# A change to a kernel

A Trainium2 kernel in raw Bass. Each change is traced through the code before it is run; then its result is given, and at the end why.

## The inputs

From the reference program:

~~~python
D_MODEL = 1024
BATCH = 1
SEQ = 1024
DEPTH = 2
N_META = 16
N_A_LAYERS = DEPTH // 2
N_B_LAYERS = DEPTH - N_A_LAYERS
POOL_WINDOWS = (2, 4, 8, 16)
N_POOL_GROUPS = len(POOL_WINDOWS)
POOL_GROUP_DIM = D_MODEL // N_POOL_GROUPS
HEAD_DIM = 64
N_Q_HEADS = D_MODEL // HEAD_DIM
N_KV_HEADS = max(1, N_Q_HEADS // 8)
GROUP = N_Q_HEADS // N_KV_HEADS
ATTN_DIM = N_Q_HEADS * HEAD_DIM
KV_DIM = N_KV_HEADS * HEAD_DIM
WINDOW = 128
BLOCK = 128
N_BUCKETS = 32
MAX_DISTANCE = 128
D_FF = (((8 * D_MODEL + 2) // 3 + 255) // 256) * 256
EPS = 1e-6
PAD_FRONT = (-N_META) % BLOCK
DEPTH_2 = 1
D_MIX = D_MODEL
D_A = D_MIX // 2
D_B = D_MIX - D_A
HEAD_A = 64
G_A = D_A // HEAD_A
HEAD_B = 64
H_B = D_B // HEAD_B
CHUNK = 128
DECAY_RANK = 64
ICLR_RANK = 64
LN_EPS = 1e-5
GN_EPS = 64e-5
ALPHA = (2 * DEPTH_2) ** 0.25
BETA = (8 * DEPTH_2) ** -0.25
N_COLS_A = 3 * D_A
N_COLS_B = 4 * D_B + DECAY_RANK + ICLR_RANK
N_COLS = N_COLS_A + N_COLS_B
_drawn_inputs = setup_inputs
def setup_inputs(seed=0):
    out = dict(first_inputs(seed))
    for name, value in second_inputs(seed + 1).items():
        if name != "x":
            out[name + "_2"] = value
    return out
def setup_inputs(seed=0):
    import zlib
    import numpy as np
    out = dict(_drawn_inputs(seed))
    spreads = {}
    factors = {'b_k': 24.984,
     'b_q': 3.522,
     'sinks': 8.0,
     'ln_v_g_2': 6.254,
     'ln_v_b_2': 28.554,
     'w_up_2': 4.854,
     'k_k_2': 25.876,
     'gn_g_2': 8.0,
     'gn_b_2': 42.921,
     'ln_b_2': 2.858,
     'b_spatial_2': 3.606}
    for name, (base, spread) in spreads.items():
        noise = np.random.default_rng([zlib.crc32(name.encode()), seed]).standard_normal(out[name].shape)
        drawn = base * np.exp(spread * noise) if base else spread * noise
        out[name] = __import__('jax').numpy.asarray(drawn.astype(out[name].dtype))
    for name, factor in factors.items():
        out[name] = (out[name] * factor).astype(out[name].dtype)
    return out
~~~

## The kernel

This version passes the check below. Parts that the changes do not touch are left out, as marked.

~~~python
import concourse.bass as bass
from concourse import mybir
from contextlib import ExitStack, contextmanager
from itertools import count, groupby
f32 = mybir.dt.float32
f32r = mybir.dt.float32r
ALU = mybir.AluOpType
ACT = mybir.ActivationFunctionType
P = 128
D = 1024
KC = D // P
SEQ = 1024
META = 16
NT = SEQ // P
# ... lines 15 to 79 left out
    same = (s // CHUNK) == (t // CHUNK)
# ... lines 81 to 183 left out
def pool_stage(b, fetch, residual, store, post_gain, pre_gain, bias):
# ... lines 185 to 189 left out
    with b.stage() as ctx:
# ... lines 191 to 209 left out
        s = {n: b.sem(ctx, "pool_" + n) for n in (
            "bands", "weights", "gains", "eps", "wg", "wh", "wl", "sq", "sd", "rs", "bs", "pt", "ph", "pl", "mx",
            "ss1", "sd1", "r1", "xg", "x", "ss2", "sd2", "r2", "xn", "tp", "xh", "xl", "stored")}
# ... lines 213 to 217 left out
        def placed(x, t):
            if t == 0:
                return x.rearrange("p k (i w) -> p k i w", i=2)[:, :, :, 0:META // 2]
            at = P * (t - 1) + (META // 2 if t <= 4 else META)
            return x[:, :, at:at + P]
# ... lines 223 to 230 left out
        with nc.Block() as block:
# ... lines 232 to 313 left out
            def _(dve):
# ... lines 315 to 323 left out
                for k in range(N + 5):
# ... lines 325 to 327 left out
                    if 0 <= t < N:
# ... lines 329 to 333 left out
                        dve.reciprocal(st[0:r, 5, t:t + 1], st[0:r, 4, t:t + 1]).then_inc(s["r1"], 1)
                        dve.wait_ge(s["r1"], t + 1)
# ... lines 336 to 423 left out
class Tail:
    STEPS = 5
    def __init__(self, b, ctx, name, tiles, residual, store, post_gain, pre_gain=None, modulate=None, cols=None,
                 ready=None, junk=None, tp=None, sole=False, loads=2, slots=2, lag_2=2, lag_h=3, lag_l=None):
        self.b, self.tiles, self.residual, self.store = b, tiles, residual, store
# ... lines 429 to 444 left out
        names = [f"rx{i}" for i in range(loads)] + ["gains", "ss1", "sd1", "r1", "xg", "x", "ss2", "sd2", "r2", "xn", "tp", "xf", "xh", "xl", "stored", "kept", "root", "xd"]
# ... lines 446 to 495 left out
    def scalar_kept(self, act, t, i):
        s, st, half = self.s, self.st, slice(512, D)
        self.ready(act, t)
        act.activation(self.junk[:, half], self.b.Y[:, t, half], ACT.Square, accum_out=st[:, 6, t:t + 1]).then_inc(s["kept"], 1)
        act.wait_ge(s["kept"], i + 1)
# ... lines 501 to 507 left out
    def vector_late(self, dve, t, bank, first):
        s, st, Y = self.s, self.st, self.b.Y
        dve.wait_ge(s["sd1"], t + 1)
        dve.reciprocal(st[:, 2, t:t + 1], st[:, 1, t:t + 1]).then_inc(s["r1"], 1)
        dve.wait_ge(s["r1"], t + 1)
# ... lines 513 to 564 left out
    def vector_first(self, dve, t):
# ... lines 566 to 568 left out
        if 0 <= t < self.N:
# ... lines 570 to 572 left out
            dve.reciprocal(st[0:r, 2, t:t + 1], st[0:r, 1, t:t + 1]).then_inc(s["r1"], 1)
            dve.wait_ge(s["r1"], t + 1)
# ... lines 575 to 637 left out
def strassen_ffn(b, fetch, name, layer, off, NS, make_tail, first_gain):
# ... lines 639 to 641 left out
    CUTS = ((0, 256, 256), (256, half, 0)) if off else ((0, half, 0),)
# ... lines 643 to 645 left out
    HQ = HALF_Q
# ... lines 647 to 652 left out
    with b.stage() as ctx:
# ... lines 654 to 680 left out
        def cache(j):
            x, at = (xh_flat, j) if j < in_h else (xl_flat, j - in_h)
            return x[:, 1024 * at:1024 * (at + 1)].rearrange("p (n f) -> p n f", f=512)
        at_z = 1024 * (HQ - in_h)
        z = xl_flat[:, at_z:at_z + 5 * 512].rearrange("p (n f) -> p n f", f=512)
        s = {n: b.sem(ctx, name + n) for n in ("r0", "chi", "clo", "cls", "sv", "sh", "sl", "t", "hi", "lo", "prod", "cp", "c", "g1", "g2", "h", "chain",
                                               "hs", "mt", "first", "zs", "ad", "sum_a", "sum_b", "h2", "l2", "pd", "ev", "acc", "last", "meta", "strips", "msum", "mout")}
# ... lines 688 to 704 left out
        def group(g):
            at = 512 * NS * g + CUTS[0][2]
            return ps[:, :, :].rearrange("p b w -> p (b w)")[:, at:at + half]
# ... lines 708 to 735 left out
        ORDER = ("P2", "P1", "P5", "P6", "P3", "P7", "P4")
        steps = [(p, j) for p in ORDER for j in range(HQ)]
        AHEAD = 3
        def parts(n):
            j, r = steps[n][1], n % R
            return ring_plain[:, r, 0], ring_plain[:, r, 1], cache(j)[:, 0], cache(j)[:, 1], KB[:, j]
        def loads(n):
            p, j = steps[n]
# ... lines 744 to 754 left out
        def sums(n):
            p = steps[n][0]
# ... lines 757 to 760 left out
            }.get(p)
        def sources(n):
            p, j = steps[n]
# ... lines 764 to 773 left out
        for n in range(len(steps)):
# ... lines 775 to 778 left out
        for n in range(len(steps)):
            made.append(made[-1] + (sums(n) is not None))
            split_at.append(split_at[-1] + len(sources(n)))
        LAST = len(steps) - 4
# ... lines 783 to 807 left out
        with nc.Block() as block:
            @block.sync
            def _(sp):
# ... lines 811 to 860 left out
                for k in range(2):
                    sp.dma_start(raw[0][:, 6, 2 * P * k:2 * P * (k + 1)], wgu[:, 0, QUARTER + 2 * P * k:QUARTER + 2 * P * (k + 1)]).then_inc(s_w[0][2] if k else s["r0"], 16)
# ... lines 863 to 887 left out
                def step_loads(n):
                    if n >= R:
                        sp.wait_ge(s["pd"], step_done(n - R))
# ... lines 891 to 928 left out
                for n in range(BEFORE + 3, len(steps)):
# ... lines 930 to 968 left out
            def _(act):
# ... lines 970 to 972 left out
                def classical_high():
# ... lines 974 to 976 left out
                    for k in range(2):
                        if k == 0:
                            act.wait_ge(s["r0"], 16)
# ... lines 980 to 995 left out
                def sum_high(n, at):
                    act.wait_ge(s["sv"], at)
# ... lines 998 to 1047 left out
                def step_high(n):
                    p = steps[n][0]
                    if sums(n):
                        act.wait_ge(s["ad"], made[n + 1])
                    if p == "P7":
                        act.wait_ge(s["sum_a"], steps[n][1] + 1)
                    if p == "P4":
                        act.wait_ge(s["sum_b"], steps[n][1] + 1)
# ... lines 1056 to 1082 left out
                def copies(first, banks, half_rows, feature):
                    for t in range(4):
                        act.wait_ge(s["pd"], tile_done(first, t))
# ... lines 1086 to 1088 left out
                for n in range(BEFORE, len(steps)):
# ... lines 1090 to 1120 left out
                for k in range(6):
                    if k < 4:
                        act.wait_ge(s["pd"], tile_done(LAST, k))
# ... lines 1124 to 1132 left out
            def _(dve):
# ... lines 1134 to 1162 left out
                def combine(out, x, y, op, at):
                    dve.wait_ge(s["sv"], at)
# ... lines 1165 to 1187 left out
                def at(m, par):
# ... lines 1189 to 1203 left out
                def body(i, par, m, wait=True, more=True, pair=True):
# ... lines 1205 to 1207 left out
                    if more:
                        made_sums(o, i + 1, wait, *at(m + par, o))
# ... lines 1210 to 1236 left out
                def feed():
# ... lines 1238 to 1250 left out
                    made_sums(0, 0, False, *at(0, 0))
# ... lines 1252 to 1298 left out
                def add_out(first, banks, half_rows, feature, ev):
                    for t in range(4):
                        y = b.Y[:, FIRST_TILE + 4 * half_rows + t, 512 * feature:512 * (feature + 1)]
                        dve.wait_ge(s["pd"], tile_done(first, t))
                        dve.wait_ge(s["ev"], ev + t + 1)
                        dve.tensor_tensor(y, y, ps[:, banks[t]], ALU.add).then_inc(s["acc"], 1)
                def run():
                    done = {P5_FIRST + AHEAD: (P5_FIRST - 1, bank_a, 0, 0, 0), P7_FIRST + AHEAD: (P7_FIRST - 1, bank_b, 0, 1, 8), P4_FIRST + AHEAD: (P4_FIRST - 1, bank_a, 1, 1, 4)}
                    for n in range(3, len(steps)):
# ... lines 1308 to 1336 left out
                        if n + 1 < len(steps):
                            step_sums(n + 1)
                        step_low(n)
                    for n in sorted(low_at):
                        if n >= len(steps):
# ... lines 1342 to 1356 left out
            def _(pe):
# ... lines 1358 to 1370 left out
                def meta_down(par, strip, first):
                    for x in range(2):
                        at = 32 * (strip + x)
                        mm = pe.matmul(ps[at:at + META, META_BANK], mt[:, par], md[strip // 2][:, 512 * x:512 * (x + 1)], start=first, stop=True, skip_group_check=True)
# ... lines 1375 to 1478 left out
                for n in range(LAST):
                    p, j = steps[n]
# ... lines 1481 to 1485 left out
                    if n == BOTH:
                        for t in range(4):
# ... lines 1488 to 1491 left out
                            mm.then_inc(s["pd"], 2)
# ... lines 1493 to 1495 left out
                    for t in range(4):
                        if j == 0:
                            emptied(p, t)
                        tile(n, t, bank[t], fresh, j == HQ - 1).then_inc(s["pd"], 1)
                    if off and n == 1:
                        meta_pair(N // 2 - 1)
                    if off and n == 7:
                        pe.wait_ge(s["strips"], 4)
                        for y in range(2):
                            if y:
                                pe.wait_ge(s["msum"], 2)
                            for x in range(2):
                                at = slice(32 * x + 64 * y, 32 * x + 64 * y + META)
                                pe.matmul(ps[0:META, bank_a[x]], b.ident[at, at], strips[at], start=(y == 0), stop=(y == 1)).then_inc(s["msum"], 1)
                for t in range(4):
                    for n in range(LAST, len(steps)):
                        if t == 0:
                            pe.wait_ge(s["l2"], split_at[n + 1])
                        mm = tile(n, t, bank_a[t], False, n == len(steps) - 1)
                    mm.then_inc(s["pd"], 1)
# ... lines 1516 to 1533 left out
def project_features(b, fetch, name, chunks, small, evac_act, evac_dve=None, raws=3, guests=(), banks=4, within=False, ready_split=False):
    M = len(chunks)
    units = [(m, n, c0, w) for m in range(M) for n, (c0, w) in enumerate(chunks[m][1])]
    of = [[u for u in range(len(units)) if units[u][0] == m] for m in range(M)]
# ... lines 1538 to 1547 left out
    with b.stage(within) as ctx:
# ... lines 1549 to 1552 left out
        s = {n: b.sem(ctx, name + n) for n in ("r0", "r1", "r2", "small", "gained", "hi", "lo", "unit", "act", "dve")}
# ... lines 1554 to 1684 left out
def project_tokens(b, fetch, name, weights, parts, small, evac, on_act=False, slots=2, raws=3, make_tail=None, order=None, side=None, ready_split=False):
# ... lines 1686 to 1688 left out
    with b.stage() as ctx:
# ... lines 1690 to 1693 left out
        s = {n: b.sem(ctx, name + n) for n in ("r0", "r1", "r2", "k1", "small", "hi", "lo", "left", "unit", "out")}
# ... lines 1695 to 1937 left out
                dve.tensor_scalar(self.w[0][0:1, 512 * c:512 * (c + 1)], self.pm[:, c % 2], 1.0 if c // 2 == 1 else 0.0, None, ALU.add).then_inc(s["row"], 1)
# ... lines 1939 to 2157 left out
class SpatialGate:
    FIRST = 4
    def __init__(self, b, ctx, U, V, G):
# ... lines 2161 to 2169 left out
        self.s = {n: b.sem(ctx, "gmlp_" + n) for n in ("in", "mask", "eps", "sq", "sd", "vn", "mm", "o", "ug", "chain")}
# ... lines 2171 to 2176 left out
    def gpsimd(self, pool):
        s = self.s
        pool.memset(self.eps[:, :], 1e-5).then_inc(s["eps"], 1)
        pool.wait_ge(s["chain"], 3)
# ... lines 2181 to 2184 left out
    def scalar(self, act, c):
        if c == 1:
            act.wait_ge(self.s["eps"], 1)
            act.wait_ge(self.s["chain"], 4)
            act.activation(self.st[:, 3], self.st[:, 2], ACT.Sqrt, bias=self.eps[:, :], scale=1.0 / HD).then_inc(self.s["sd"], 1)
    def vector(self, dve, c, out):
        s, st, U, V = self.s, self.st, self.U, self.V
        grp = lambda x: x.rearrange("p t (g d) -> p (t g) d", d=HD)
        row = lambda x, i: x[:, i].rearrange("p (g o) -> p g o", o=1).broadcast_to([P, NT * GA, HD])
        tiles = lambda x: x[:, :].rearrange("p (o f) -> p o f", o=1).broadcast_to([P, NT, DA])
        if c == 0:
            self.link = link = linker(dve, s["chain"])
# ... lines 2197 to 2219 left out
    def tensor(self, pe, t):
# ... lines 2221 to 2224 left out
        for g in self.HALF.get(t, ()):
# ... lines 2226 to 2237 left out
class GateGuest(Guest):
    ORDER = [16] + list(range(4, 8)) + list(range(0, 4)) + list(range(8, 16))
    def __init__(self, b, ctx, PB, tris, out_a, bonus_out, gate_out):
# ... lines 2241 to 2257 left out
        self.s = {n: b.sem(ctx, "gates_" + n) for n in (
            "in", "kept", "eps", "th", "pair", "rate", "added", "decay", "raw", "sq", "ind", "sd", "rn", "back", "kk", "ab", "part", "key", "rk", "sum", "bv",
# ... lines 2260 to 2276 left out
    def sync(self, sp, m):
        ins, s = self.b.ins, self.s
        if m == 1:
# ... lines 2280 to 2288 left out
            sp.dma_start(self.out_a, self.b.Y[:, 0:4].rearrange("p a (t f) -> p (a t) f", f=DA)).then_inc(s["kept"], 16)
# ... lines 2290 to 2293 left out
        if m == NB:
# ... lines 2295 to 2297 left out
            sp.wait_ge(s["kept"], 16)
# ... lines 2299 to 2304 left out
    def scalar_step(self, act, m):
# ... lines 2306 to 2309 left out
        if 2 <= m < 6:
            c = m - 2
            act.wait_ge(s["in"], 176)
            act.wait_ge(s["kept"], 16)
# ... lines 2314 to 2448 left out
        gates = GateGuest(b, ctx, PB, tris, out_a, bonus_out, gate_out)
        order = gates.ORDER
        started = []
        def evac_act(act, m, n, c0, w, bank, s_dve, u):
            if not started:
                started.append(1)
                act.activation(shifted[:, :, 0:1], mu[:, 0:2].rearrange("p (a o) -> p a o", o=1), ACT.Copy, scale=0.0).then_inc(s_zero, 1)
            if m >= 2:
                act.wait_ge(s_dve, 2 * (m - 1))
            return act.activation(shifted[:, m % 2, 1 + c0:1 + c0 + w], bank, ACT.Copy)
        def evac_dve(dve, m, n, c0, w, bank, s_dve, u):
            if m == 0 and n == 0:
                dve.wait_ge(s_zero, 1)
            now, before = shifted[:, m % 2, 1 + c0:1 + c0 + w], shifted[:, m % 2, c0:c0 + w]
            if u >= 2:
                dve.wait_ge(s_dve, u - 1)
            dve.tensor_tensor(diff[u % 2][:, 0:w], before, now, ALU.subtract).then_inc(s_diff, 1)
            dve.wait_ge(s_diff, 2 * m + n + 1)
            gates.free(dve, m, n)
            return dve.scalar_tensor_tensor(gates.place(m)[:, c0:c0 + w], diff[u % 2][:, 0:w], mu[:, order[m]:order[m] + 1], now, ALU.mult, ALU.add)
        project_features(b, lambda sp: None, "w_in_b_", [(ins["w_in_b_2"][i], SLICES_SEQ, None) for i in order], [(mu[:, :], ins["mu_b_2"])], evac_act, evac_dve, raws=2,
                         guests=(gates,), banks=3, within=True)
class Marks:
    def __init__(self, sem, names):
        self.sem, self.names, self.n = sem, names, 0
    def mark(self, ins, name):
        assert self.names[self.n % len(self.names)] == name, (self.names[self.n % len(self.names)], name)
        self.n += 1
        ins.then_inc(self.sem, 1)
    def wait(self, eng, t, name):
        if t >= 0:
            eng.wait_ge(self.sem, t * len(self.names) + self.names.index(name) + 1)
def recurrence_stage(b, PB, kk, ab, lw, tris, later):
    nc, ins = b.nc, b.ins
    H = CHUNK
    LV = 6
    HL = 2 * (LV - 1)
    r, k, v = (PB[:, 4 * i:4 * i + 4] for i in range(3))
    with b.stage() as ctx:
        cst = b.sb(ctx, "masks", [P, 3 + LV, 2, H])
        trix, eye, triu = (cst[:, i].rearrange("p a t -> p (a t)") for i in (0, 1, 2 + LV))
        lvl = [cst[:, 2 + l].rearrange("p a t -> p (a t)") for l in range(LV)]
        ein = b.sb(ctx, "ein", [P, 4, 4, P])
        ex = PB[:, 16].rearrange("p (a c t) -> p a c t", a=2, c=4)
        T = b.sb(ctx, "tokens_first", [P, 3, 3, DA])
        LT = b.sb(ctx, "LT", [P, 2, 2, 2, P])
        AK = b.sb(ctx, "AK", [P, DA])
        RBK = b.sb(ctx, "RBK", [P, 3, 2, DA])
        XX = b.sb(ctx, "XX", [P, 3, 2, 4, P])
        Uo = b.sb(ctx, "Uo", [P, 2, 2, 2, P])
        mid = b.sb(ctx, "mid", [P, 2, 2, P])
        MV = b.sb(ctx, "MV", [P, DA])
        R = b.sb(ctx, "R", [P, DA])
        SA = b.sb(ctx, "SA", [P, DA])
        S = b.sb(ctx, "S", [P, 4, H])
        Sx = b.sb(ctx, "Sx", [P, 4, H])
        inv = b.ps(ctx, "inv_ps", [P, 2, 2, 512])
        wk = b.ps(ctx, "work_ps", [P, 2, 512])
        ch = b.ps(ctx, "chain_ps", [P, 512])
        yp = b.ps(ctx, "y_ps", [P, 512])
        center = b.sb(ctx, "center", [P, H])
        s_in, s_c, s_cen, s_later = (b.sem(ctx, "rec_" + n) for n in ("in", "const", "center", "later"))
        def marks(name, names):
            return Marks(b.sem(ctx, "rec_" + name), names)
        halves = range(HL)
        pu = marks("pe_cum", ["cum"])
        pa = marks("pe_pre", ["ab", "ab1", "ak", "tx", "tab", "tkv"])
        pp = marks("pe_p", [f"p{h}" for h in halves])
# ... lines 2517 to 2523 stand in the diff
        am = marks("act_mv", ["mv"])
        asa = marks("act_sa", ["sa00", "sa01", "sa10", "sa11"])
        af = marks("act_first", ["abk", "v"])
        ad = marks("act_y", ["y"])
        dk = marks("dve_decayed", ["at", "bt", "kt", "rt"])
        da = marks("dve_pre", ["xm0", "xm", "lt", "rb", "lt1", "ak", "rk"])
        dl = marks("dve_add", [f"a{h}" for h in halves])
        dd = marks("dve_chain", ["r00", "r01", "sx0", "s0", "r10", "r11", "sx1", "s1"])
        po = marks("pool_u", [f"u{l}" for l in range(1, LV)])
        pi = marks("pool_eye", ["eye"])
        def rows(i):
            return slice(H * i, H * (i + 1))
        def at(e, q):
            return rows(q if e == 0 else 1 - q)
        def tok(t):
            return slice(P * t, P * (t + 1))
        def chunk(t, q):
            return slice(P * t + H * q, P * t + H * (q + 1))
        def head(e, c):
            return slice(4 * H * e + H * c, 4 * H * e + H * (c + 1))
        def halves_of(x):
            return x.rearrange("p (e g x) -> p e g x", e=2, g=2)
        def wide(m):
            return m.rearrange("p (o u t) -> p o u t", o=1, u=1).broadcast_to([P, 2, 2, P])
        def turned(t):
            return XX[:, t % 3, :, 1:3]
        def XT(t, e, c, q):
            return XX[at(e, q), t % 3, c // 2, 1 + e, H * (c % 2):H * (c % 2 + 1)]
        def Xi(t, e, c, q):
            return XX[rows(q), t % 3, c // 2, 3 * e, H * (c % 2):H * (c % 2 + 1)]
        def TF(t, i, e, c, q):
            return T[at(e, q), (t - (e == 1 and q == 0)) % 3, i, head(e, c)]
        def parts(i):
            return wk[:, :, :].rearrange("p e (g c i x) -> p i g e c x", g=2, c=2, i=2)[:, i]
        def products(g):
            return inv[:, g].rearrange("p e (s x) -> p (e s) x", s=4)[:, 0:8:5]
        def slot(t, l):
            return (t * (LV - 1) + l - 1) % 2
        with nc.Block() as block:
            @block.sync
            def _(sp):
                src = ins["cst"][:, C_TRIX64:C_END].rearrange("p (l t) -> p l t", t=H)
                for i in range(2):
                    sp.dma_start(cst[:, :, i], src).then_inc(s_in, 16)
                for dst, kept in later:
                    sp.dma_start(dst, kept).then_inc(s_later, 16)
                b.fetch_first(sp, ins["w_out_2"][0:P, 0:512])
                sp.wait_ge(s_later, 16 * len(later))
            @block.gpsimd
            def _(pool):
                pool.memset(S[:, :, :], 0.0).then_inc(s_c, 1)
                pool.wait_ge(s_in, 32)
                pool.tensor_scalar(center[:, :], cst[:, 1, 0], -1.0 / HD, None, ALU.add).then_inc(s_cen, 1)
                def other(t, l):
                    da.wait(pool, t, "lt1")
                    if l >= 3:
                        pp.wait(pool, t, f"p{2 * (l - 3) + 1}")
                    else:
                        pp.wait(pool, t - 1, f"p{2 * (l + LV - 4) + 1}")
                    po.mark(pool.tensor_tensor(Uo[:, slot(t, l)], LT[:, t % 2], wide(lvl[l]), ALU.mult), f"u{l}")
                def start(t):
                    da.wait(pool, t, "xm")
                    pi.mark(pool.tensor_tensor(turned(t), turned(t), wide(eye), ALU.add), "eye")
                    other(t, 1)
                start(0)
                for t in range(NT):
                    for l in range(2, LV):
                        other(t, l)
                    if t + 1 < NT:
                        start(t + 1)
            @block.scalar
            def _(act):
                def exps(t, names):
                    cum = wk[:, :, :].rearrange("p q (c x t) -> p x q c t", c=4, x=2)
                    out = lambda x: x.rearrange("p c (q t) -> p q c t", q=2)
                    for n in names:
                        pu.wait(act, t, "cum")
                        if n == "eex":
                            dk.wait(act, t - 1, "kt")
                            ae.mark(act.activation(out(ex[:, 0]), cum[:, 1], ACT.Exp), n)
                        elif n == "eneg":
                            ae.mark(act.activation(out(ex[:, 1]), cum[:, 0], ACT.Exp, scale=-1.0), n)
                        else:
                            dd.wait(act, t - 4, "s1")
                            ae.mark(act.activation(out(ein[:, t % 4]), cum[:, 0], ACT.Exp), n)
                def inverse_start(t):
                    pa.wait(act, t, "tx")
                    px.wait(act, t - 2, f"x{HL - 1}")
# ... lines 2612 to 2621 stand in the diff
                    pf.wait(act, 0, "first")
                    af.mark(act.activation(T[rows(1), 2, 0:2, 4 * H:8 * H], yp[rows(1), :].rearrange("p (i x) -> p i x", i=2), ACT.Copy), "abk")
                    af.mark(act.activation(T[rows(1), 2, 2, 4 * H:8 * H], ch[rows(1), 0:4 * H], ACT.Copy), "v")
                def middle(t, h):
                    g = h % 2
                    pp.wait(act, t, f"p{h}")
                    if h >= 2:
                        px.wait(act, t, f"x{h - 2}")
                    else:
                        px.wait(act, t - 1, f"x{h + HL - 2}")
# ... lines 2632 to 2643 stand in the diff
                inverse_start(0)
                tokens(0, "tab")
                tokens(0, "tkv")
                first_odd()
                for t in range(NT + 1):
                    more = t + 1 < NT
                    for h in halves:
                        if h == 0 and t + 2 < NT:
# ... lines 2652 to 2657 stand in the diff
                            applied(t - 1, 1)
                        if h == 5 and t < NT:
                            pm.wait(act, t, "mv")
                            dd.wait(act, t - 1, "r11")
                            am.mark(act.activation(MV[:, :], wk[:, 0], ACT.Copy), "mv")
                        if h == 7 and more:
# ... lines 2664 to 2670 stand in the diff
                        if t < NT:
                            middle(t, h)
            @block.vector
            def _(dve):
                def decayed(t, n):
                    if n == "at":
                        ae.wait(dve, t, "eex")
                        dk.mark(dve.tensor_tensor(kk[:, :, tok(t)], kk[:, :, tok(t)], ex[:, 0], ALU.mult), n)
                    elif n == "rt":
                        ae.wait(dve, t, "ein")
                        dk.mark(dve.tensor_tensor(r[:, :, tok(t)], r[:, :, tok(t)], ein[:, t % 4], ALU.mult), n)
                    else:
                        x = ab if n == "bt" else k
                        ae.wait(dve, t, "eneg")
                        dk.mark(dve.tensor_tensor(x[:, :, tok(t)], x[:, :, tok(t)], ex[:, 1], ALU.mult), n)
                def masked(t):
                    pa.wait(dve, t, "ab")
                    pd.wait(dve, t - 3, "sa1")
                    for e in range(2):
                        m = lvl[0].rearrange("p (o c x) -> p o c x", o=1, c=2).broadcast_to([P, 2, 2, H])
# ... lines 2691 to 2697 stand in the diff
                    src = parts(1)[:, :, 0] if e == 0 else wk[:, 1, 0:4 * H].rearrange("p (g c x) -> p g c x", g=2, c=2)
                    da.mark(dve.tensor_tensor(LT[:, t % 2, :, e].rearrange("p g (c x) -> p g c x", c=2), src, m, ALU.mult), n)
                def read(t, i, n):
                    src = wk[:, :, :].rearrange("p e (c i x) -> p i e c x", c=4, i=2)[:, 0]
                    m = cst[:, 2 + LV, 0:1].rearrange("p o (u x) -> p o u x", u=1).broadcast_to([P, 2, 4, H])
                    da.mark(dve.tensor_tensor(RBK[:, t % 3, i].rearrange("p (e c x) -> p e c x", e=2, c=4), src, m, ALU.mult), n)
                def odd(t):
                    pa.wait(dve, t, "ab1")
                    half(t, 1, "lt1")
                def keys(t):
                    pa.wait(dve, t, "ak")
                    pm.wait(dve, t - 1, "mv")
                    src = wk[:, :, :].rearrange("p e (c i x) -> p i e c x", c=4, i=2)[:, 1]
                    m = cst[:, 0, 0:1].rearrange("p o (u x) -> p o u x", u=1).broadcast_to([P, 2, 4, H])
                    da.mark(dve.tensor_tensor(AK[:, :].rearrange("p (e c x) -> p e c x", e=2, c=4), src, m, ALU.mult), "ak")
                    read(t, 1, "rk")
                def added(t, h):
                    g = h % 2
                    px.wait(dve, t, f"x{h}")
                    lo, hi = (1, 3) if h // 2 == LV - 2 else (0, 4)
                    x = XX[:, t % 3, g, lo:hi].rearrange("p s x -> p (s x)")
                    dl.mark(dve.tensor_tensor(x, x, inv[:, g].rearrange("p e x -> p (e x)")[:, P * (1 + lo):P * (1 + hi)], ALU.add), f"a{h}")
                def received(t, q):
                    pd.wait(dve, t, f"r{q}")
                    am.wait(dve, t, "mv")
                    for e in range(2):
                        o, x = at(e, q), slice(4 * H * e, 4 * H * (e + 1))
# ... lines 2725 to 2731 stand in the diff
                    dd.mark(dve.tensor_tensor(S[:, :, :], Sx[:, :, :], d, ALU.mult), f"s{q}")
                dve.wait_ge(s_c, 1)
                for n in ("at", "bt", "kt"):
                    decayed(0, n)
                dve.wait_ge(s_in, 32)
                decayed(0, "rt")
                masked(0)
                odd(0)
                keys(0)
                for n in ("at", "bt", "kt", "rt"):
                    decayed(1, n)
                for t in range(NT + 1):
                    more = t + 1 < NT
                    for h in halves:
                        if h < 2:
                            if t:
                                added(t - 1, HL + h - 2)
                        elif t < NT:
                            added(t, h - 2)
# ... lines 2751 to 2757 stand in the diff
                                stepped(t - 1, 0)
                            if more:
                                masked(t + 1)
                        if h == 4:
                            if t:
                                received(t - 1, 1)
                            if more:
                                odd(t + 1)
                        if h == 6 and t:
                            stepped(t - 1, 1)
                        if h == 6 and more:
                            keys(t + 1)
            @block.tensor
            def _(pe):
                def cum(t):
                    if t == 1:
                        ae.wait(pe, 0, "ein")
                    else:
                        aa.wait(pe, t - 2, "tkv")
                    for c in range(4):
                        for q in range(2):
                            mm = pe.matmul(wk[:, q, P * c:P * (c + 1)], lw[rows(q), t, P * c:P * (c + 1)], tris[rows(q)].rearrange("p a t -> p (a t)"), start=True, stop=True)
                    pu.mark(mm, "cum")
                def both(left, t, e, c, q):
                    pair = PB[rows(e), c:c + 13:12, chunk(t, q)]
                    return pe.matmul(wk[at(e, q), e, 2 * H * c:2 * H * (c + 1)], left[rows(e), c, chunk(t, q)], pair, start=True, stop=True)
                def inner(t):
                    dk.wait(pe, t, "rt")
                    if t + 1 < NT:
                        ae.wait(pe, t + 1, "ein")
                    else:
                        aa.wait(pe, t - 1, "tkv")
                    for c in range(4):
                        for q in range(2):
                            for e in range(2):
                                mm = both(ab, t, e, c, q)
                    pa.mark(mm, "ab")
                def inner_odd(t):
                    da.wait(pe, t, "rb")
                    for c in range(4):
                        for q in range(2):
                            mm = pe.matmul(wk[rows(q), 1, H * c:H * (c + 1)], ab[rows(1), c, chunk(t, q)], kk[rows(1), c, chunk(t, q)], start=True, stop=True)
                    pa.mark(mm, "ab1")
                def keys(t):
                    if t:
                        am.wait(pe, t - 1, "mv")
                    da.wait(pe, t, "lt1")
                    for c in range(4):
                        for q in range(2):
                            for e in range(2):
                                mm = both(k, t, e, c, q)
                    pa.mark(mm, "ak")
                def inverse_start(t):
                    pi.wait(pe, t, "eye")
                    da.wait(pe, t, "rk")
                    for c in range(4):
                        for q in range(2):
                            for e in range(2):
                                o = H * c
                                mm = pe.matmul(wk[rows(q), e, o:o + H], XT(t, e, c, q), cst[at(e, q), 1, 0], start=True, stop=True)
                    pa.mark(mm, "tx")
                def turn(t, srcs, n):
                    aa.wait(pe, t, "xi" if n == "tab" else "tab")
                    dk.wait(pe, min(t + 1, NT - 1), "kt")
                    for c in range(4):
                        for i, src in enumerate(srcs):
                            for e in range(2):
                                x0 = P * t + H * e
# ... lines 2826 to 2832 left out
                    pa.mark(mm, n)
                def turn_first_odd():
# ... lines 2835 to 2837 left out
                    pf.mark(mm, "first")
                def product(t, h):
# ... lines 2840 to 2845 left out
                        dl.wait(pe, t - 1, f"a{h + HL - 2}")
                    for cc in range(2):
                        c, o = 2 * g + cc, slice(H * cc, H * (cc + 1))
                        for q in range(2):
                            for e in range(2):
                                mm = pe.matmul(inv[at(e, q), g, e, P * e + H * cc:P * e + H * (cc + 1)], Uo[rows(q), slot(t, l), g, e, o], Xi(t, e, c, q), start=True, stop=True)
                    pp.mark(mm, f"p{h}")
                def update(t, h):
                    l, g = 1 + h // 2, h % 2
                    al.wait(pe, t, f"m{h}")
                    for cc in range(2):
                        c, o = 2 * g + cc, slice(H * cc, H * (cc + 1))
                        if l < LV - 1:
                            for q in range(2):
                                for e in range(2):
                                    x0 = 0 if e else P
                                    pe.matmul(inv[rows(q), g, e, x0 + H * cc:x0 + H * (cc + 1)], XT(t, e, c, q), mid[at(e, q), g, e, o], start=True, stop=True)
                        for q, e in ((0, 0), (1, 0), (1, 1), (0, 1)):
                            mm = pe.matmul(inv[at(e, q), g, 0, (2 + e) * P + H * cc:(2 + e) * P + H * (cc + 1)], mid[at(e, q), g, e, o], XT(t, e, c, q), start=True, stop=True)
                    px.mark(mm, f"x{h}")
                def values(t):
                    da.wait(pe, t, "ak")
                    aa.wait(pe, t, "tkv")
                    da.wait(pe, min(t + 1, NT - 1), "lt1")
                    if t == 0:
                        af.wait(pe, 0, "v")
                    for c in range(4):
                        for q in range(2):
                            for e in range(2):
                                mm = pe.matmul(wk[at(e, q), 0, head(e, c)], AK[at(e, q), head(e, c)], TF(t, 2, e, c, q), start=True, stop=True)
                    pm.mark(mm, "mv")
                def chain(t, n):
                    q = int(n[-1]) if n[-1] in "01" else 0
                    if n in ("ys0", "ys1"):
                        if q:
                            dd.wait(pe, t, "s0")
                        else:
                            if t == 0:
                                af.wait(pe, 0, "v")
                            ad.wait(pe, t - 1, "y")
                            dd.wait(pe, t - 1, "s1")
                            dk.wait(pe, t, "rt")
                        for c in range(4):
                            for e in range(2):
                                mm = pe.matmul(yp[rows(e), P * c + H * q:P * c + H * (q + 1)], S[rows(e), c], r[rows(e), c, chunk(t, q)],
                                               start=(q == 0 and c == 0), stop=False, skip_group_check=True)
                    elif n in ("r0", "r1"):
                        if q:
                            dd.wait(pe, t, "s0")
                        else:
                            dd.wait(pe, t - 1, "s1")
                        for c in range(4):
                            for e in range(2):
                                mm = pe.matmul(ch[at(e, q), head(e, c)], kk[rows(e), c, chunk(t, q)], S[rows(e), c], start=True, stop=True)
                    elif n in ("sa0", "sa1"):
                        dl.wait(pe, t, f"a{HL - 1}")
                        dd.wait(pe, t, f"r{q}1")
                        for c in range(4):
                            for e in range(2):
                                mm = pe.matmul(ch[at(e, q), head(e, c)], XT(t, e, c, q), R[at(e, q), head(e, c)], start=True, stop=True)
                    elif n in ("st0", "st1"):
                        asa.wait(pe, t, f"sa{q}1")
                        for c in range(4):
                            for i in (1, 0):
                                for e in range(2):
                                    right = TF(t, 2, e, c, q) if i else SA[at(e, q), head(e, c)]
                                    mm = pe.matmul(ch[rows(e), H * c:H * (c + 1)], TF(t, i, e, c, q), right, start=(i == 1), stop=(i == 0))
                    else:
                        da.wait(pe, t, "rk")
                        if q:
                            dd.wait(pe, t, "sx1")
                        else:
                            asa.wait(pe, t, "sa01")
                        for c in range(4):
                            for i in range(2):
                                for e in range(2):
# ... lines 2922 to 2928 stand in the diff
                inner_odd(0)
                keys(0)
                pe.wait_ge(s_in, 32)
                pe.wait_ge(s_c, 1)
                inverse_start(0)
                turn(0, (ab,), "tab")
# ... lines 2935 to 2941 stand in the diff
                        if h == 0 and t + 2 < NT:
                            cum(t + 2)
# ... lines 2944 to 2949 stand in the diff
                            if h == 4:
                                inner_odd(t + 1)
                            if h == 6:
                                keys(t + 1)
                            if h == 7:
                                inverse_start(t + 1)
                            if h == 8:
                                turn(t + 1, (ab,), "tab")
                            if h == 9:
                                turn(t + 1, (k, v), "tkv")
                        if h == 5 and t < NT:
                            values(t)
                        if t < NT:
                            product(t, h)
                        if h:
                            if t < NT:
                                update(t, h - 1)
                        elif t:
                            update(t - 1, HL - 1)
def recurrent_output(b, PB, bv, later, joined, gates):
    nc, ins = b.nc, b.ins
    y, gated = PB[:, 0:4], PB[:, 12:16]
    with b.stage() as ctx:
        ind = b.sb(ctx, "gn_ind", [P, 4, 8])
        back = b.sb(ctx, "gn_back", [8, 4, P])
        eps = b.sb(ctx, "gn_eps", [P, 1])
        cols = b.sb(ctx, "gn_cols", [P, 2, 4])
        sq = b.sb(ctx, "gn_sq", [P, 8, 512])
        sd = b.sb(ctx, "gn_sd", [8, 2, 2, 512])
        pp = b.ps(ctx, "gn_ps", [P, 4, 512])
        s = {n: b.sem(ctx, "gn_" + n) for n in ("in", "eps", "mm", "dve", "act", "sq", "rs", "aff", "sum", "out", "gates", "joined")}
        units = [("var", i) for i in range(2)] + [("back", i) for i in range(8)]
        def emptied(eng, u):
            if units[u][0] == "var":
                eng.wait_ge(s["act"], units[u][1] + 1)
            else:
                eng.wait_ge(s["dve"], units[u][1] + 1)
        def sl(i):
            return i % 4, slice(512 * (i // 4), 512 * (i // 4 + 1))
        with nc.Block() as block:
            @block.sync
            def _(sp):
                sp.dma_start(ind[:, :, :], ins["cst"][:, C_IND:C_BACK].rearrange("p (f h) -> p f h", h=8)).then_inc(s["in"], 16)
                sp.dma_start(back[:, :, :], ins["cst"][0:8, C_BACK:C_TRIX64].rearrange("h (f p) -> h f p", p=P)).then_inc(s["in"], 16)
                sp.dma_start(cols[:, 0], ins["gn_g_2"]).then_inc(s["in"], 16)
                sp.dma_start(cols[:, 1], ins["gn_b_2"]).then_inc(s["in"], 16)
                sp.dma_start(*later).then_inc(s["gates"], 16)
                sp.dma_start(*joined).then_inc(s["joined"], 16)
                sp.wait_ge(s["joined"], 16)
            @block.gpsimd
            def _(pool):
                pool.memset(eps[:, :], 64e-5).then_inc(s["eps"], 1)
                for i in range(8):
                    c, t = sl(i)
                    pool.wait_ge(s["aff"], i + 1)
                    pool.tensor_tensor(y[:, c, t], y[:, c, t], bv[:, c, t], ALU.add).then_inc(s["sum"], 1)
            @block.tensor
            def _(pe):
                pe.wait_ge(s["in"], 64)
                for u, (what, i) in enumerate(units):
                    if u >= 4:
                        emptied(pe, u - 4)
                    if what == "var":
                        for c in range(4):
                            pe.wait_ge(s["sq"], 4 * i + c + 1)
                            mm = pe.matmul(pp[0:8, u % 4], ind[:, c], sq[:, 4 * i + c], start=(c == 0), stop=(c == 3))
                    else:
                        pe.wait_ge(s["rs"], i // 4 + 1)
# ... lines 3018 to 3226 left out
~~~

## The check

Each version is built for the chip and then run in the instruction-level simulator with its race detector on. The run must end, and the outputs must be finite and agree with the reference within bounds. A version can fail by a data race, a semaphore race, a deadlock, NaN or inf, wrong values, a read of memory that it has not written, or a refusal by the build. The simulator fills memory that was never written with NaN and refuses most reads of bytes that still belong to an earlier tile.

## Change 1, to the kernel above

~~~diff
--- before.py
+++ after.py
@@ -2517,7 +2517,8 @@
         px = marks("pe_x", [f"x{h}" for h in halves])
         pm = marks("pe_mv", ["mv"])
         pf = marks("pe_first_odd", ["first"])
-        pd = marks("pe_chain", ["ys0", "r0", "sa0", "st0", "r1", "ys1", "sa1", "y0", "st1", "y1"])
+        pd = marks("pe_chain", ["r0", "sa0", "st0", "r1", "sa1", "st1"])
+        py = marks("pe_y", ["ys0", "ys1", "y0", "y1"])
         ae = marks("act_exps", ["eex", "eneg", "ein"])
         aa = marks("act_pre", ["xi", "tab", "tkv"])
         al = marks("act_mid", [f"m{h}" for h in halves])
@@ -2612,10 +2613,11 @@
                     aa.mark(act.activation(XX[:, t % 3, :, 0:4:3], wk[:, :, 0:4 * H].rearrange("p e (g x) -> p g e x", g=2), ACT.Copy), "xi")
                 def tokens(t, n):
                     pa.wait(act, t, n)
-                    pd.wait(act, t - 2, "y0")
                     if n == "tab":
+                        pd.wait(act, t - 2, "st0")
                         out, src = T[:, t % 3, 0].rearrange("p (e x) -> p e x", e=2), wk[:, :, 0:4 * H]
                     else:
+                        py.wait(act, t - 2, "y0")
                         out, src = T[:, t % 3, 1:3].rearrange("p i (e x) -> p i e x", e=2), wk[:, :, :].rearrange("p e (i x) -> p i e x", i=2)
                     aa.mark(act.activation(out, src, ACT.Copy), n)
                 def first_odd():
@@ -2632,12 +2634,12 @@
                     al.mark(act.activation(mid[:, g], products(g), ACT.Copy), f"m{h}")
                 def applied(t, q):
                     pd.wait(act, t, f"sa{q}")
-                    pd.wait(act, t - 1, "y1")
+                    py.wait(act, t - 1, f"y{q}")
                     for e in range(2):
                         o, x = at(e, q), slice(4 * H * e, 4 * H * (e + 1))
                         asa.mark(act.activation(SA[o, x], ch[o, x], ACT.Copy), f"sa{q}{e}")
                 def kept(t):
-                    pd.wait(act, t, "y1")
+                    py.wait(act, t, "y1")
                     ad.mark(act.activation(r[:, :, tok(t)], yp[:, :].rearrange("p (c t) -> p c t", c=4), ACT.Copy), "y")
                 exps(0, ("eex", "eneg", "ein"))
                 exps(1, ("eex", "eneg", "ein"))
@@ -2652,6 +2654,8 @@
                             exps(t + 2, ("eex", "eneg"))
                         if h == 1 and t + 2 < NT:
                             exps(t + 2, ("ein",))
+                        if h == 1 and t >= 2:
+                            kept(t - 2)
                         if h == 2 and t:
                             applied(t - 1, 0)
                         if h == 5 and t:
@@ -2664,7 +2668,7 @@
                             inverse_start(t + 1)
                         if h == 8 and more:
                             tokens(t + 1, "tab")
-                        if h == 8 and t:
+                        if h == 8 and t == NT:
                             kept(t - 1)
                         if h == 9 and more:
                             tokens(t + 1, "tkv")
@@ -2691,7 +2695,7 @@
                         da.mark(dve.tensor_tensor(turned(t)[:, :, e].rearrange("p g (c x) -> p g c x", c=2), parts(1)[:, :, e], m, ALU.mult), "xm" if e else "xm0")
                     po.wait(dve, t - 2, f"u{LV - 1}")
                     half(t, 0, "lt")
-                    pd.wait(dve, t - 3, "y1")
+                    py.wait(dve, t - 3, "y1")
                     read(t, 0, "rb")
                 def half(t, e, n):
                     m = trix.rearrange("p (o c x) -> p o c x", o=1, c=2).broadcast_to([P, 2, 2, H])
@@ -2725,7 +2729,7 @@
                         dd.mark(dve.tensor_tensor(R[o, x], ch[o, x], MV[o, x], ALU.add), f"r{q}{e}")
                 def stepped(t, q):
                     pd.wait(dve, t, f"st{q}")
-                    pd.wait(dve, t, "ys1" if q else "ys0")
+                    py.wait(dve, t, "ys1" if q else "ys0")
                     dd.mark(dve.tensor_tensor(Sx[:, :, :], S[:, :, :], ch[:, 0:4 * H].rearrange("p (c t) -> p c t", c=4), ALU.add), f"sx{q}")
                     dd.wait(dve, t, f"sx{q}")
                     d = ein[:, t % 4, :, H * q + H - 1:H * q + H].broadcast_to([P, 4, H])
@@ -2751,7 +2755,7 @@
                         if h == 1 and t:
                             received(t - 1, 0)
                         if t + 2 < NT:
-                            for n in (("at",), ("bt",), ("kt", "rt"))[h] if h < 3 else ():
+                            for n in {0: ("at", "bt"), 2: ("kt", "rt")}.get(h, ()):
                                 decayed(t + 2, n)
                         if h == 3:
                             if t:
@@ -2922,7 +2926,7 @@
                                     left = TF(t, 2, e, c, q) if i else SA[at(e, q), head(e, c)]
                                     mm = pe.matmul(yp[rows(e), P * c + H * q:P * c + H * (q + 1)], left, RBK[at(e, q), t % 3, i, head(e, c)],
                                                    start=False, stop=(i == 1), skip_group_check=True)
-                    pd.mark(mm, n)
+                    (py if n[0] == "y" else pd).mark(mm, n)
                 cum(0)
                 cum(1)
                 inner(0)
@@ -2935,7 +2939,7 @@
                 pe.wait_ge(s_cen, 1)
                 turn(0, (k, v), "tkv")
                 turn_first_odd()
-                steps = {0: ("ys0", "r0"), 2: ("sa0",), 3: ("st0",), 4: ("r1", "ys1"), 5: ("sa1", "y0"), 6: ("st1",), 7: ("y1",)}
+                steps = {0: ("r0",), 2: ("sa0", "ys0"), 3: ("st0",), 4: ("r1", "ys1"), 5: ("sa1",), 6: ("st1",), 8: ("y0",)}
                 for t in range(NT + 1):
                     more = t + 1 < NT
                     for h in halves:
@@ -2944,6 +2948,10 @@
                         if t:
                             for n in steps.get(h, ()):
                                 chain(t - 1, n)
+                        if h == 1 and t >= 2:
+                            chain(t - 2, "y1")
+                        if h == 8 and t == NT:
+                            chain(t - 1, "y1")
                         if more:
                             if h == 3:
                                 inner(t + 1)
~~~

### Trace

1. Hunks in order.
 - Marks: `pd` drops from ten names to six (`r0 sa0 st0 r1 sa1 st1`). A new semaphore `py` holds `ys0 ys1 y0 y1`.
 - `tokens`: "tab" (writes T part 0) waits `st0` of t-2; "tkv" (T parts 1,2) waits `py` `y0` of t-2.
 - `applied` (SA) waits `y{q}` of t-1 instead of `y1`. `kept` (reads yp, writes r) waits `py`.
 - ACT loop: `kept(t-2)` at h=1 for t>=2, and `kept(t-1)` at h=8 only for t==NT.
 - `masked` (RBK) waits `py` `y1` of t-3. `stepped` (S, Sx, ch) waits `py` `ys`.
 - DVE: the `bt` decay moves from h=1 to h=0.
 - PE: the mark is chosen by n[0]. `ys0` moves to h=2 after `sa0`, `y0` to h=8, and `y1` to h=1 of the next trip, or h=8 at t==8.

2. Mark order, since `mark` asserts it. PE trip 1 gives r0(0), sa0, ys0, st0, r1, ys1, sa1, st1, y0(0). Trip 2 gives r0(1), y1(0) at h=1, then sa0(1), ys0(1). Trip 8 gives y1(6) at h=1, and at h=8 `steps` issues y0(7) before the new line issues y1(7). The `py` sequence is ys0 ys1 y0 y1 for each of t=0..7, and `pd` also cycles correctly. `kept` runs for 0..6 in trips 2..8 and for 7 at trip 8 h=8, so `ad` counts 1..8. No assertion fires.

3. yp accumulation. ys0(t) has `start=(q == 0 and c == 0)`, which, as the Trainium skill's PSUM page has it, clears the written bits of the whole bank in the quadrants written. Could it clear y1(t-1) before it is read? PE order puts y1(t-1) at h=1 and ys0(t) at h=2 of trip t+1, and ys0 also executes `ad.wait(pe, t - 1, "y")`. ys1 then finds clear bits and overwrites, while y0 and y1 add onto their own 64 columns. The two e starts touch separate quadrant pairs. The order within the bank is the old one, ys0, ys1, y0, y1. `kept` reads yp only after y1, and the next ys0 waits `ad`, so no PE write overlaps that read.

4. Does ys0's wait for `ad` close a cycle? At trip 2, ACT h=0 does exps and `middle(2,0)`; h=1 does ein, then kept(0) waiting for y1(0). PE y1(0) sits at h=1 and waits `da` rk(0) and `dd` sx1(0), the latter from DVE trip 1 h=6. PE reaches it without needing ACT's h=1 work. kept(0) then releases ys0(1) at h=2. ACT `applied(1,0)` at h=2 needs sa0(1), issued just before ys0. At trip 8, y1(7) needs sx1(7), which DVE makes at h=6 after st1(7) and ys1(7), both already issued. No cycle here.

5. r0 used to stand behind ys0 and its waits. For t=0, ys0 waited `af` "v", which protects ch, read by `first_odd`. Is r0(0) now free to overwrite ch during that read? `values(0)`, at PE trip 0 h=5, executes `af.wait(pe, 0, "v")`, and r0(0) is later on PE at trip 1. For kk, `inner(t)` already waited `dk` rt(t), which follows `at`. For ch from the preceding tile, r0 waits `dd` s1(t-1), after sx1 read ch. Closed.

6. S. ys0(t) must see S before chunk 0 updates it. `stepped(t,0)` waits st0 and `py` ys0 before writing Sx and then S. ys1 waits s0, and `stepped(t,1)` waits ys1. r0 and r1 precede st0 and st1 on PE, and the Trainium skill's TensorE page says matmuls complete in program order. Both readers of S precede its write.

7. T has three slots. TF for e=1, q=0 reads slot t-1, so slot (t-3)%3 is still used by tile t-2. Part 0 is read by st0(t-3), st1(t-3) and st0(t-2); "tab" waits st0(t-2), the last of them. Parts 1 and 2 are read by these too, and part 2 also by y1(t-3), y0(t-2) and `values(t-2)`. "tkv" waits y0(t-2), which PE issues at trip t-1 h=8; y1(t-3) was at h=1 of the same trip, and values(t-2) at trip t-2. Middle trip, t=5: ACT h=9 calls tokens(6,"tkv"), waiting y0(4), issued by PE at trip 5 h=8 ahead of `turn` tkv at h=9. y0(4) waits sa01(4), from ACT h=2. No overwrite and no hang.

8. SA. Does waiting only y0(t-1) leave y1(t-1) exposed? q=0 writes rows 0 by columns 0:256 and rows 1 by columns 256:512; q=1 writes the opposite two rectangles. y1 reads only q=1's. `applied(t,1)` waits y1(t-1), issued at h=1 of the trip whose h=5 makes the copy. The previous st0/st1 reads precede the new sa0/sa1 on PE, and ACT waits for those. Disjoint bytes or an explicit wait in each case.

9. RBK, slot t%3. y1(t) now reads it as late as trip t+2 h=1. The next writer, rb(t+3), is called from `masked(t+3)` at DVE trip t+2 h=3 and waits y1(t). rk(t+3) follows on DVE, behind that wait. At trip 2, masked(3) waits y1(0), issued at PE h=1. The lag fits by two steps of h and is enforced by a wait.

10. y1's own inputs: it waits rk(t) and sx1(t). SA q=1 was already awaited by PE through sa11 in st1, and T's v was awaited by `values` through tkv. For y0 the wait on sa01 remains.

11. kept(t) overwrites r at tok(t), later than before. Readers of that chunk are `both` in inner/keys for t, ys0 and ys1, all earlier on PE than y1(t). `decayed` touches tok(t) before inner. No reader wants the old r afterwards.

12. `bt` at DVE h=0 waits eneg(t+2). ACT makes it at h=0 from cum(t+2), which PE issues at h=0. eex there waits kt(t+1), from the preceding DVE trip (the prologue for tile 1). cum(t+2) waits tkv(t), from ACT trip t-1 h=9. The printed `added(t-1, HL-2)` stands ahead of `bt`, so product(t,0), which waits a8(t-1), is not blocked. The order stays at, bt, kt, rt; rt at h=2 needs ein, issued on ACT before kept. The next eex waits kt, which also follows bt's read of ex.

13. `masked` still waits `pd` sa1(t-3), a remaining name, for XX. Lines 2840 to 2845, the start of product, are left out, but the diff leaves them unchanged. `py` has one incrementing engine and monotone waits, so no other increment can satisfy them. One more semaphore is the only resource added; the total in use cannot be formed.

14. Ranking: no fault was found. The riskiest new access is y1(t), reading RBK and T one trip later; it is closed by `py.wait(dve, t - 3, "y1")` and, for T, by `py.wait(act, t - 2, "y0")` with PE order. The next riskiest is r0(0) on ch, closed by the `af` wait in `values`. The forecast is a pass with unchanged arithmetic.

Verdict before the run: it passes the check (chance of passing: 93 in 100).

### Result

The version failed with a data race.

~~~text
PsumBankConflict: PSUM bank conflict (core 0): PE WRITE(y_ps) and the earlier PE WRITE(y_ps) both use PSUM bank 7, partitions 0-31, and nothing orders them: the earlier instruction is PE instruction #14684 and engine PE is only synchronized with PE instructions through #14669. PSUM collision: two Tensor Engine matmuls from different row tiles (stationary operands at SBUF partitions 0 and 64, tiling mode 64x64) write the same PSUM bank quadrant (partitions 0-63 and 0-63) without ordering. The PE array runs different row tiles of one tiling mode concurrently; on trn2 this is NRT error 1004 (PSUM_COLLISION) at 4 or more fp32 columns per matmul and silently wrong sums at 1-2 columns.
Prior Instruction I-21930 :  PE Matmult out=[dt.float32@y_ps_set+384:[[512, 64], [1, 64]]] in=[dt.float32@RBK_set+1728:[[3072, 64], [1, 64]], dt.float32@tokens_first_set+2752:[[4608, 64], [1, 64]]] start_tensor_calc=False stop_tensor_calc=True tile_size=(64, 64) tile_position=(0, 0) 
Current Instruction I-21934 :  PE Matmult wait:S[rec_dve_chain]>=63 out=[dt.float32@y_ps_set+64:[[512, 64], [1, 64]]] in=[dt.float32@RBK_set+197632:[[3072, 64], [1, 64]], dt.float32@SA_set+32768:[[512, 64], [1, 64]]] start_tensor_calc=False stop_tensor_calc=False tile_size=(64, 64) tile_position=(64, 0) 
~~~

## Trying a fix

The message names two PE writes to PSUM bank 7, partitions 0-31. The earlier, `y_ps_set+384` at tile position (0, 0), is `c=3, e=0, i=1` of y0; the current one, `y_ps_set+64` at (64, 0), is the first matmul of y1. Its wait for 63 is 7*8+7, so sx1 of tile 7. That wait reaches PE only through st1(7). The change put y0 behind st1, and at t=8, h=8 `chain(t - 1, "y1")` follows y0(7) directly. The 16 matmuls of y0 after #14669 put the 15th at #14684. Queue order does not separate row tiles. Earlier tiles have waited PE round trips between: `turn` for tkv, or at t=7 `update(7, 8)`. The y1 branch must wait for y0's own mark; there it covers every placement. No other printed `yp` step changes row tile unordered.

~~~diff
--- before.py
+++ after.py
@@ -2919,4 +2919,5 @@
                         if q:
                             dd.wait(pe, t, "sx1")
+                            py.wait(pe, t, "y0")
                         else:
                             asa.wait(pe, t, "sa01")
~~~

For tile 7 the new wait asks `py` for 7*4+3 = 31, the increment on y0's last matmul, so all of y0 is finished before y1 changes row tile. y0 is always issued earlier on PE and y1's own increment follows the wait, so neither a deadlock nor a semaphore race is expected. Arithmetic and allocation stay as they are. After y1(7) this stage has only `kept(7)` left; the small risk is a fault in it or later. Chance of passing: 95 in 100.

The patched version passed the check.

The run confirms the wait: the version passes, though it was not run on a chip. The patch cures the fault, since y1(7) can no longer start before the last matmul of y0(7) has finished. For tiles 0 to 6 the wait repeats an order that the round trips through ACT already give. What it gives up is the overlap of y0 and y1 in the last trip; the moves of `ys0`, `y0`, `y1` and `kept` all stay.

## Why change 1 failed

The rule that decides the case is on the Trainium skill's PSUM page: different row tiles may not write one bank and quadrant at the same time, and software has to keep them apart. For one `e`, `at(e, q)` gives y0 and y1 opposite row halves, while both write `yp[rows(e)]`.

Before the change y0 stood at h=5, `st1` at h=6 and y1 at h=7. `sx1` is made after `st1`, so y1's wait on it covered y0 as well.

The fault is one of the chip too: that page measured error 1004 for such writes from four fp32 columns up, and these have 64.

The trace in hindsight. Step 3 went wrong: "The order within the bank is the old one, ys0, ys1, y0, y1." It treated queue order as enough between PE writes and tested only the accumulation bits. Completion in program order does not stop two row tiles from running at once.

Step 2 had already placed y0(7) and y1(7) side by side at h=8, and step 10 listed y1's waits without asking which PE instructions `sx1` covers. Two printed lines answer it: `at` returns `rows(q if e == 0 else 1 - q)`, and `steps` puts `st1` at 6, ahead of y0 at 8. Step 14 then ranked RBK, T and `ch` as the risks and passed over `yp` itself. The patched version adds the one wait that these steps did not ask for; steps 7, 8 and 9, on T, SA and RBK, hold.

To carry over. When a change moves matmuls that write one PSUM bank, or the waits between them, compare the row tiles, given by the stationary start partitions, of each pair whose outputs share a quadrant. Where they differ in one tiling mode, name the wait or the explicit drain that covers the earlier one, in the last trip too, where the products and updates between them are absent.
